# A change to a kernel

A Trainium2 kernel in Tile. Each change is traced through the code before it is run; then its result is given, and at the end why.

## The inputs

From the reference program:

~~~python
D_MODEL = 1024
BATCH = 1
SEQ = 2048
DEPTH = 1
ATTN_HEADS = 8
KV_HEADS = 2
Q_PER_KV = ATTN_HEADS // KV_HEADS
HEAD_DIM = 64
D_ATTN = ATTN_HEADS * HEAD_DIM
D_KV = KV_HEADS * HEAD_DIM
WINDOW = 128
BLOCK = 128
NUM_BUCKETS = 32
MAX_DISTANCE = 128
D_SSM = 512
SSM_GROUP = 16
N_SSM_GROUPS = D_SSM // SSM_GROUP
SSM_STATE = 64
N_DIRS = 2
N_BRANCHES = 2
EPS = 1e-6
NEG_INF = -1e30
D_IN = D_ATTN + 2 * D_KV + D_ATTN + 2 * D_SSM + N_BRANCHES * D_MODEL
SPLITS = (D_ATTN,
          D_ATTN + D_KV,
          D_ATTN + 2 * D_KV,
          2 * D_ATTN + 2 * D_KV,
          2 * D_ATTN + 2 * D_KV + D_SSM,
          2 * D_ATTN + 2 * D_KV + 2 * D_SSM)
D_MIX = D_MODEL
ATTN_HEADS_2 = 4
QK_NOPE_DIM = 128
QK_ROPE_DIM = 64
QK_HEAD_DIM = QK_NOPE_DIM + QK_ROPE_DIM
V_HEAD_DIM = 128
ATTN_WIDTH = ATTN_HEADS_2 * V_HEAD_DIM
Q_LORA_RANK = 256
KV_LORA_RANK = 128
ROPE_THETA = 10000.0
Q_BLOCK = 128
LRU_WIDTH = D_MIX - ATTN_WIDTH
LRU_HEADS = 4
CONV_WIDTH = 4
LRU_C = 8.0
def setup_inputs(seed=0):
    out = dict(first_inputs(seed))
    for name, value in second_inputs(seed + 1).items():
        if name != "x":
            out[name + "_2"] = value
    return out
def setup_inputs(seed=0):
    import zlib
    import numpy as np
    out = dict(_drawn_inputs(seed))
    spreads = {}
    factors = {'norm_gain': 5.748,
     'b_gate': 8.0,
     'attn_sink': 8.0,
     'ssm_a_re': 64.0,
     'ssm_a_im': 2.793,
     'ssm_log_dt': 2.903,
     'ssm_b_re': 3.746,
     'ssm_b_im': 3.616,
     'ssm_c_re': 3.399,
     'ssm_c_im': 3.391,
     'b_glu': 8.0,
     'norm1_g_2': 3.147,
     'q_a_norm_2': 7.001,
     'kv_a_norm_2': 4.613,
     'q_norm_2': 8.0,
     'k_norm_2': 8.0,
     'lru_ba_2': 28.549,
     'lru_bx_2': 20.953,
     'attn_out_norm_2': 11.848,
     'lru_out_norm_2': 11.089,
     'b_router_group_2': 17.292,
     'b_router_expert_2': 20.927,
     'conv_b_2': 2.756,
     'norm2_g_2': 4.729}
    for name, (base, spread) in spreads.items():
        noise = np.random.default_rng([zlib.crc32(name.encode()), seed]).standard_normal(out[name].shape)
        drawn = base * np.exp(spread * noise) if base else spread * noise
        out[name] = __import__('jax').numpy.asarray(drawn.astype(out[name].dtype))
    for name, factor in factors.items():
        out[name] = (out[name] * factor).astype(out[name].dtype)
    return out
~~~

## The kernel

This version passes the check below. Parts that the changes do not touch are left out, as marked.

~~~python
import itertools
from contextlib import ExitStack
import numpy as np
import concourse.bass as bass
import concourse.bacc as bacc
import concourse.tile as tile
from concourse import mybir
from concourse.bass_utils import run_bass_kernel_spmd
F32 = mybir.dt.float32
F32R = mybir.dt.float32r
BF16 = mybir.dt.bfloat16
I32 = mybir.dt.int32
AF = mybir.ActivationFunctionType
OP = mybir.AluOpType
PSUM = bass.MemoryType.PSUM
DRAM = bass.MemoryType.DRAM
P = 128
S = 2048
D = 1024
NT = S // P
EPS = 1e-6
TWO_PI = 6.283185307179586
def f32(ap):
    return ap.bitcast(F32)
def dap(t, offset, ap):
    return bass.AP(tensor=t.tensor, offset=t.offset + offset, ap=ap)
class Kernel:
# ... lines 28 to 34 stand in the diff
    AHEAD = 3
    BANKS = {"p1": dict(fm=2, mm=3, po=1, tr=2),
             "p235": dict(mm=2, pj=1, tr=2, pq=2, pk=1)}
    def __init__(self, tc, a, out, dbg=None, stages=None):
        self.tc, self.nc, self.a, self.out, self.dbg, self.stages = tc, tc.nc, a, out, dbg or {}, stages
    def split(self, src, hi, lo, scale=None, act=True):
        nc = self.nc
        if not act:
            nc.vector.tensor_scalar(hi, src, 1.0 if scale is None else scale, None, op0=OP.mult)
            nc.vector.scalar_tensor_tensor(lo, src, 1.0 if scale is None else scale, f32(hi), op0=OP.mult, op1=OP.subtract)
        elif scale is None:
            nc.scalar.copy(hi, src)
            nc.vector.tensor_tensor(lo, src, f32(hi), OP.subtract)
        else:
            nc.scalar.activation(hi, src, AF.Copy if isinstance(scale, float) else AF.Identity, scale=scale)
            nc.vector.scalar_tensor_tensor(lo, src, scale, f32(hi), op0=OP.mult, op1=OP.subtract)
    def mm3(self, ps, lh, ll, rh, rl, start, stop):
        mm = self.nc.tensor.matmul
        mm(ps, lh, rh, start=start, stop=False)
        mm(ps, lh, rl, start=False, stop=False)
        mm(ps, ll, rh, start=False, stop=stop)
    def rsqrt(self, y, v, pool, n, tag):
# ... lines 57 to 59 left out
        for _ in range(3):
# ... lines 61 to 64 left out
        for s in c[:3]:
# ... lines 66 to 70 left out
            nc.vector.scalar_tensor_tensor(y, t, float(-3.0 * s * s), y, op0=OP.add, op1=OP.mult)
    def build(self):
        tc, nc = self.tc, self.nc
        with ExitStack() as ctx:
            self.cst = cst = ctx.enter_context(tc.tile_pool(name="cst", bufs=1, reuse_waits="tile"))
            self.dr = ctx.enter_context(tc.tile_pool(name="dr", bufs=1, space=DRAM))
            from concourse.masks import make_identity
# ... lines 78 to 83 stand in the diff
            self.zT = self.dram("zT", (1024, S))
            self.tgT = self.dram("tgT", (2048, S))
            self.g_d = self.dram("g_d", (32, P, 2, 2, 17 * 16))
            self.we_d = self.dram("we_d", (32, P, 2, 2, P))
            self.k_d = self.dram("k_d", (32, 2, 16, 496))
            self.attT = self.dram("attT", (512, S))
            self.yT = self.dram("yT", (512, S))
            self.hs_d = self.dr.tile([8, P, 2, 1024], F32, name="hs_d")
            self.bias_d = self.dram("bias_d", (8, P, 512))
            self.mod_d = self.dram("mod_d", (6, D))
            self.ssmT = self.dram("ssmT", (512, S))
            self.mT = self.dram("mT", (D, S))
# ... lines 96 to 104 left out
            self.ones = cst.tile([P, 1], F32, name="ones")
# ... lines 106 to 112 left out
    def psum(self, ctx, **banks):
        self.banks = banks
        self.ps = ctx.enter_context(self.tc.tile_pool(name="ps", bufs=1, space=PSUM, reuse_waits="tile"))
    def pool(self, ctx, name, side="left"):
        return ctx.enter_context(self.tc.tile_pool(name=name, bufs=1, side=side, reuse_waits="tile"))
    def bank(self, use):
        return self.ps.tile([P, 512], F32, name=use, tag=use, bufs=self.banks[use])
    def mmps(self):
        return self.bank("mm")
    def trps(self):
        return self.bank("tr")
    def dram(self, name, shape):
        if name in self.dbg:
            return self.dbg[name]
        return self.dr.tile(list(shape), F32, name=name)
    def p1(self):
        tc, nc, a = self.tc, self.nc, self.a
        pool = self.pool
# ... lines 131 to 136 stand in the diff
            nc.sync.dma_start(gain, a["norm_gain"][0].rearrange("(k p) -> p k", p=P))
            bg = wp.tile([P, 16], F32, name="bg")
            nc.sync.dma_start(bg, a["b_gate"][0].rearrange("(k p) -> p k", p=P))
            nc.vector.tensor_scalar(bg, bg, 0.5, None, op0=OP.mult)
            def wload(c0, pool=wp):
                w = wp.tile([P, 8, P], F32, name="w", bufs=2)
                nc.sync.dma_start(w, w_in[:, c0:c0 + P].rearrange("(k p) n -> p k n", p=P))
                wh = pool.tile([P, 8, P], F32R, name="wh", bufs=2)
                wl = pool.tile([P, 8, P], F32R, name="wl", bufs=2)
                self.split(w, wh, wl)
                return wh, wl
            def unit(w, h, t, evac):
                pm = self.bank("fm")
                ts = slice(t % 2 * 512, t % 2 * 512 + 512)
# ... lines 151 to 155 left out
                def f(t, pm):
                    o = ev()
                    nc.scalar.copy(o, pm)
                    nc.sync.dma_start(dst[r0:r0 + P, t * 512:(t + 1) * 512], o)
                return f
            def ev_silu(dst, r0):
                def f(t, pm):
                    o = ev()
                    nc.scalar.activation(o, pm, AF.Tanh, scale=0.5)
                    nc.vector.scalar_tensor_tensor(o, o, 1.0, pm, op0=OP.add, op1=OP.mult)
                    nc.sync.dma_start(dst[r0:r0 + P, t * 512:(t + 1) * 512], o)
                return f
            def ev_gate(dst, j):
                def f(t, pm):
                    o = ev()
                    nc.scalar.activation(o, pm, AF.Tanh, bias=bg[:, j:j + 1], scale=0.5)
                    nc.sync.dma_start(dst[j * P:(j + 1) * P, t * 512:(t + 1) * 512], o)
# ... lines 173 to 179 stand in the diff
            rest = [(1792 + j * P, ev_silu(self.zT, 512 + j * P)) for j in range(4)]
            rest += [(2304 + j * P, ev_gate(self.tgT, j)) for j in range(16)]
            with ExitStack() as c1:
                B = half(pool(c1, "hb"))
                H = (A, A, B, B)
                with ExitStack() as c2:
                    t0 = pool(c2, "as", "right")
# ... lines 187 to 189 left out
                    ws = [wload(c0, p) for (c0, _), p in zip(qkvz, (wp, wp, w0, w0))]
                    for c in range(4):
                        for w, (_, f) in zip(ws, qkvz):
# ... lines 193 to 208 left out
                tiles(rest[:self.FILL0])
                with ExitStack() as c2:
                    up, mo = pool(c2, "up", "right"), pool(c2, "mo", "right")
                    u = self.u_load(up, wp, w_in)
                    for q in range(12):
# ... lines 214 to 238 stand in the diff
                debt += first
                with tc.manual_schedule(engines={mybir.EngineType.PE, mybir.EngineType.Activation}):
                    for cost in itertools.chain([0.0], main):
                        debt += ratio * cost
                        while debt > 0.0:
                            c = next(fill, None)
                            if c is None:
                                debt = min(debt, 1.0)
# ... lines 247 to 259 stand in the diff
                self.attn_setup(kp)
                self.attn_bias_load(kp)
                weave(self.attn_stream(pool(c1, "ap", "right")), self.RATIO, 15.0)
            with ExitStack() as c1:
                sp = pool(c1, "sp", "right")
                self.s5_setup(sp)
                weave(self.s5_stream(sp), self.RATIO2, 10.0)
                for _ in fill:
                    pass
            with ExitStack() as c1:
                bw = pool(c1, "bw", "right")
                self.wsm = self.branch_weights(bw, "w_branch_ssm")
# ... lines 272 to 291 stand in the diff
            for k in range(4):
                nc.sync.dma_start(y[:, k], self.yT[k * P:(k + 1) * P, ts])
            z = gp.tile([P, 4, 512], F32, name="z2", bufs=2)
            nc.sync.dma_start(z, self.zT[512:, ts].rearrange("(k p) t -> p k t", p=P))
            yh = gp.tile([P, 4, 512], F32R, name="yh", bufs=2)
            yl = gp.tile([P, 4, 512], F32R, name="yl", bufs=2)
            for k in range(4):
                self.split(y[:, k], yh[:, k], yl[:, k])
            for j in range(4):
# ... lines 301 to 360 stand in the diff
        for i in range(4):
# ... lines 362 to 370 left out
            xs.append(t)
        ts = slice(c % 2 * 512, c % 2 * 512 + 512)
# ... lines 373 to 377 left out
    def u_load(self, up, wp, w_in):
        nc = self.nc
        uh = up.tile([P, 8, 512], F32R, name="uh")
        ul = up.tile([P, 8, 512], F32R, name="ul")
# ... lines 382 to 386 left out
    def u_columns(self, u, wp, A, B):
        nc = self.nc
        uh, ul = u
        for i, h in enumerate((A, B)):
            for s in range(8):
                pm = self.bank("fm")
                for k in range(8):
                    self.mm3(pm, h[k][:, 0, s::8], h[k][:, 1, s::8], uh[:, k], ul[:, k], k == 0, k == 7)
                o = wp.tile([P, 512], F32, name="ev", bufs=3)
                nc.scalar.copy(o, pm)
                for j in range(2):
                    nc.sync.dma_start(self.u_d[64 * i:64 * i + 64, 15 - s - 8 * j, :], o[j::2])
    def trig(self, pool, turns, cos, sin, tag):
        nc = self.nc
        shape = list(turns.shape)
        big = 1.5 * 2.0 ** 23
        n = pool.tile(shape, F32, name=f"trn_{tag}", tag=f"{tag}_t", bufs=1)
# ... lines 404 to 412 stand in the diff
        nc.scalar.activation(t, x, AF.Tanh, scale=scale * 0.5)
# ... lines 414 to 416 left out
    def exp_wide(self, pool, x):
        nc = self.nc
        sh = list(x.shape)
        n, r, e = (pool.tile(sh, F32, name=f"xw{i}", tag=f"xw{i}", bufs=1) for i in range(3))
# ... lines 421 to 430 left out
    def s5_tables(self, cb):
        tc, nc, a = self.tc, self.nc, self.a
        cst = self.cst
# ... lines 434 to 440 left out
        with tc.tile_pool(name="cb0", bufs=1, reuse_waits="tile") as c0:
# ... lines 442 to 481 left out
            nc.vector.tensor_tensor(self.Dd, self.ident[:16, None, :16].to_broadcast([16, 32, 16]),
                                    dcol[:, :, None].to_broadcast([16, 32, 16]), OP.mult)
            T = lambda n: c0.tile([P, 64], F32, name=n)
            rdT, tuT, crT, ciT = T("rdT"), T("tuT"), T("crT"), T("ciT")
            for src, dst in ((rd, rdT), (tu, tuT), (cr, crT), (ci, ciT)):
                two = c0.tile([64, 2, 64], F32, name="two", bufs=1)
                nc.vector.tensor_copy(two, src[:, None, :].to_broadcast([64, 2, 64]))
                pt = self.trps()
                nc.tensor.transpose(pt[:, :64], two.rearrange("p a b -> p (a b)"), self.ident[:64, :64])
                nc.vector.tensor_copy(dst, pt[:, :64])
            self.exp_small(c0, self.r16, rdT, 16.0, "r16")
            nc.vector.tensor_scalar(self.f16[:, :32], tuT[:, :32], 16.0, None, op0=OP.mult)
            nc.vector.tensor_scalar(self.f16[:, 32:], tuT[:, 32:], -16.0, None, op0=OP.mult)
# ... lines 495 to 500 stand in the diff
            for d in range(2):
                sl = slice(32 * d, 32 * d + 32)
                X = c0.tile([P, 32, 17], F32, name="X")
                M = c0.tile([P, 32, 17], F32, name="M")
                eb = ex[:, d:d + 1, :].to_broadcast([P, 32, 17])
                nc.vector.tensor_tensor(X, rdT[:, sl, None].to_broadcast([P, 32, 17]), eb, OP.mult)
                self.exp_small(c0, M, X, 1.0, "pw")
                X = c0.tile([P, 32, 17], F32, name="X")
                nc.vector.tensor_tensor(X, tuT[:, sl, None].to_broadcast([P, 32, 17]), eb, OP.mult)
                self.trig(c0, X, self.Ar[:, sl], self.Ai[:, sl], "pw")
                nc.vector.tensor_tensor(self.Ar[:, sl], self.Ar[:, sl], M, OP.mult)
                nc.vector.tensor_tensor(self.Ai[:, sl], self.Ai[:, sl], M, OP.mult)
                BR = c0.tile([P, 32, 16], F32, name="BR")
# ... lines 514 to 547 left out
    def s5_group_consts(self, cb, g):
# ... lines 549 to 553 left out
        sh = [P, 2, 17, 16]
# ... lines 555 to 563 left out
        sh = [P, 2, 16, 16]
# ... lines 565 to 571 left out
        pt = self.trps()
# ... lines 573 to 612 left out
    def attn_setup(self, kp):
# ... lines 614 to 620 left out
        with tc.tile_pool(name="ks", bufs=1, side="right", reuse_waits="tile") as t0:
            for c in range(2):
                for kv in range(2):
                    k2 = t0.tile([P, 1024], F32, name="k2", bufs=4)
                    src = self.qkvT[512 + kv * 64:576 + kv * 64, c * 1024:(c + 1) * 1024]
# ... lines 626 to 633 left out
        pt = self.trps()
# ... lines 635 to 639 left out
    def attn_stream(self, ap):
        units = [(n, kv) for n in range(16) for kv in range(2)]
        live = {}
        order = ["t0", "x0", "s0", "x1", "t1", "x2", "s1", "v0", "x3", "t2", "s2", "v1", "s3", "v2"]
# ... lines 644 to 665 left out
    def attn_load(self, ap, n, kv):
# ... lines 667 to 669 left out
            zt = self.zt = ap.tile([P, 4, P], F32, name="zt", bufs=2)
            for k in range(2):
                nc.sync.dma_start(zt[k * 64:k * 64 + 64], self.zT[k * 256:k * 256 + 256, n * P:(n + 1) * P].rearrange("(j p) t -> p j t", p=64))
        q2 = ap.tile([P, 4, P], F32, name="q2", bufs=2)
        src = self.qkvT[kv * 256:kv * 256 + 256, n * P:(n + 1) * P].rearrange("(j p) t -> p j t", p=64)
# ... lines 675 to 682 left out
    def attn_scores(self, ap, u, j):
# ... lines 684 to 687 left out
        kv, W, k0, s, m = u["kv"], u["W"], u["k0"], u["s"], u["m"]
        h = kv * 4 + j
        pm = self.mmps()
# ... lines 691 to 710 left out
    def attn_turn(self, ap, u, kt):
# ... lines 712 to 714 left out
        pt = self.trps()
# ... lines 716 to 719 left out
        self.split(pt, th, tl)
    def attn_values(self, ap, u, kt):
        nc = self.nc
        n, kv = u["n"], u["kv"]
        if kv == 0 and kt == 0:
            self.po = self.bank("po")
        po, last = self.po, kt == u["nk"] - 1
        b = (n - 1 + u["j0"] + kt) % 4
        self.mm3(po, self.vh[b][:, kv], self.vl[b][:, kv], u["th"][kt], u["tl"][kt], kv == 0 and kt == 0, kv == 1 and last)
        if kv == 1 and last:
            o = u["zt"]
            nc.vector.tensor_tensor(o, po.rearrange("p (j t) -> p j t", j=4), o, OP.mult)
            for k in range(2):
# ... lines 733 to 743 stand in the diff
        self.xh = [sp.tile([P, 2, 2, 130], F32R, name=f"xh{i}") for i in range(2)]
        self.xl = [sp.tile([P, 2, 2, 130], F32R, name=f"xl{i}") for i in range(2)]
# ... lines 746 to 748 left out
    def s5_stream(self, sp):
        live = {}
        for i in range(19):
            a, r, o, f = live.get(i), live.get(i - 1), live.get(i - 2), live.pop(i - 3, None)
            if i < 16:
                a = live[i] = self.s5_load(sp, i)
                yield 0.4
# ... lines 756 to 780 left out
            if r:
                self.s5_states(r)
                yield 0.86
            if o:
                self.s5_output(sp, o, 1)
                yield 1.3
            yield from turn()
    def s5_load(self, sp, b):
        nc = self.nc
        G0 = 2 * b
        u = dict(b=b, uh=[], ul=[], uf=[], we=[])
        sh = [P, 2, 2, P]
        fv = self.f16.rearrange("p (d g) -> p d g", d=2)[:, :, G0:G0 + 2]
        rv = self.r16.rearrange("p (d g) -> p d g", d=2)[:, :, G0:G0 + 2]
        flat = self.flat
        for n in ("ang", "cos", "sin", "dec", "E", "Z", "rt"):
            u[n] = sp.tile(sh, F32, name=n, bufs=2)
        nc.gpsimd.tensor_tensor(u["ang"], fv[:, :, :, None].to_broadcast(sh), self.kk[:, None, None, :].to_broadcast(sh), OP.mult)
        self.trig(sp, flat(u["ang"]), flat(u["cos"]), flat(u["sin"]), "rot")
        dec = u["dec"]
        nc.scalar.copy(dec, rv[:, :, :, None].to_broadcast(sh))
        nc.vector.memset(dec[:, 0, :, 0:1], 0.0)
        nc.vector.memset(dec[:, 1, :, 127:128], 0.0)
        if b == 0:
            self.s5_u(sp, 0)
        for i in range(2):
            g = G0 + i
            we = sp.tile([P, 2, 2, P], F32, name="we", bufs=3)
            nc.sync.dma_start(we, self.we_d[g])
            c0 = (g % 8) * 16
            pu = self.trps()
            ug = sp.tile([P, 16, 16], F32, name="ug", bufs=2)
            nc.gpsimd.tensor_copy(ug, self.ub[:, :, c0:c0 + 16])
            for h in range(2):
                nc.tensor.transpose(pu[:, h * P:(h + 1) * P], ug[:, 8 * h:8 * h + 8].rearrange("p s c -> p (s c)"), self.ident)
            uh = sp.tile([P, 2, P], F32R, name="uh", bufs=6)
            ul = sp.tile([P, 2, P], F32R, name="ul", bufs=6)
            uf = sp.tile([P, 2, P], F32, name="uf", bufs=2)
            nc.vector.tensor_copy(uf, pu[:, :256].rearrange("p (h k) -> p h k", h=2))
            self.split(uf, uh, ul)
            for n, t in (("uh", uh), ("ul", ul), ("uf", uf), ("we", we)):
                u[n].append(t)
        if b % 4 == 3 and b < 15:
            self.s5_u(sp, b // 4 + 1)
        return u
    def s5_u(self, sp, q):
        self.ub = sp.tile([P, 16, P], F32, name="ub", bufs=1)
        self.nc.sync.dma_start(self.ub, self.u_d[:, :, P * q:P * q + P])
    def s5_ends(self, u, i):
        pe = self.mmps()
        for d in range(2):
            for h in range(2):
                self.nc.tensor.matmul(pe[:, d * P:(d + 1) * P], u["we"][i][:, d, h], u["uf"][i][:, h], start=h == 0, stop=h == 1)
        self.nc.scalar.copy(u["E"][:, :, i], pe[:, :256].rearrange("p (d k) -> p d k", d=2))
# ... lines 835 to 847 stand in the diff
        nc.vector.tensor_tensor_scan(Zf[:, :256], df[:, :256], tf[:, :256], 0.0, op0=OP.mult, op1=OP.add)
        nc.vector.tensor_tensor_scan(Zf[:, 256:][:, ::-1], df[:, 256:][:, ::-1], tf[:, 256:][:, ::-1], 0.0, op0=OP.mult, op1=OP.add)
    def s5_states(self, u):
# ... lines 851 to 859 stand in the diff
        for d in range(2):
            o = 1 - d
            self.split(rt[:, d], xh[:, d, :, o:o + P], xl[:, d, :, o:o + P])
    def s5_output(self, sp, u, i):
        nc = self.nc
        b = u["b"]
        xh, xl = self.xh[b % 2], self.xl[b % 2]
        if b % 4 == 0 and i == 0:
            self.yb = sp.tile([P, 16, P], F32, name="yb", bufs=1)
        g = 2 * b + i
        T = sp.tile([P, 2, 2, 256], F32R, name="T", bufs=2)
        for j in range(2):
            for h in range(2):
                nc.sync.dma_start(f32(T[:, j, h]), dap(self.k_d, (g * 2 + j) * 16 * 496 + h * 128, [[16, 8], [496, 16], [1, 256]]))
        G = sp.tile([P, 2, 2, 272], F32R, name="G", bufs=2)
        nc.sync.dma_start(f32(G), self.g_d[g])
        uh, ul = u["uh"][i], u["ul"][i]
        py = self.bank("po")
        for h in range(2):
            self.mm3(py[:, :256], uh[:, h], ul[:, h], T[:, 0, h], T[:, 1, h], h == 0, False)
        for d in range(2):
            j = 16 * (1 - d)
            self.mm3(py[:, :256], xh[:, d, i, d:d + P], xl[:, d, i, d:d + P], G[:, 0, d, j:j + 256], G[:, 1, d, j:j + 256], False, d == 1)
        c0 = (g % 8) * 16
        nc.scalar.copy(self.yb[:, :, c0:c0 + 16], py[:, :256].rearrange("p (t c) -> p t c", c=16))
    def s5_turn(self, sp, c):
        nc = self.nc
        pt = self.trps()
        for i in range(4):
            nc.tensor.transpose(pt[:, i * P:(i + 1) * P], self.yb[:, 4 * c + i, :], self.ident)
# ... lines 890 to 898 left out
        nc.scalar.activation(s, s, AF.Tanh, scale=0.7978845608028654)
# ... lines 900 to 906 left out
    def modulation(self, mo, q):
        nc, a = self.nc, self.a
        if q == 0:
            c = self.modc = mo.tile([P, 8], F32, name="c")
            t = mo.tile([P, 8], F32, name="ct")
            nc.sync.dma_start(c, a["c_2"].rearrange("o (k p) -> p (o k)", p=P))
            nc.scalar.activation(t, c, AF.Tanh, scale=0.5)
            nc.vector.scalar_tensor_tensor(c, t, 1.0, c, op0=OP.add, op1=OP.mult)
            nc.vector.tensor_scalar(c, c, 0.5, None, op0=OP.mult)
        c = self.modc
        qs = slice(q * 512, (q + 1) * 512)
        acc = mo.tile([P, 512], F32, name="acc", bufs=1)
        for k in range(8):
            w = mo.tile([P, 512], F32, name="wa", bufs=5)
            nc.sync.dma_start(w, a["w_ada_2"][0, k * P:(k + 1) * P, qs])
            if k == 0:
                nc.vector.tensor_scalar(acc, w, c[:, 0:1], None, op0=OP.mult)
            else:
                nc.vector.scalar_tensor_tensor(acc, w, c[:, k:k + 1], acc, op0=OP.mult, op1=OP.add)
        row = mo.tile([1, 512], F32, name="row", bufs=1)
        nc.sync.dma_start(row, a["b_ada_2"][:, qs])
        pm = self.bank("po")
        nc.tensor.matmul(pm[:1], self.ones, acc, start=True, stop=True)
        nc.vector.tensor_tensor(row, row, pm[:1], OP.add)
        nc.sync.dma_start(self.mod_d[q // 2:q // 2 + 1, q % 2 * 512:q % 2 * 512 + 512], row)
    def load_split(self, pool, src, k, n, tag, scale=None, sbufs=2, stage=None):
        nc = self.nc
        wh = pool.tile([P, k, n], F32R, name=f"{tag}h")
        wl = pool.tile([P, k, n], F32R, name=f"{tag}l")
        for i in range(k):
            w = pool.tile([P, n], F32, name=f"{tag}s", bufs=sbufs) if stage is None else pool.tile([P, D], F32, name="st", tag=stage, bufs=5)[:, :n]
            nc.sync.dma_start(w, src[i * P:(i + 1) * P, :])
            self.split(w, wh[:, i], wl[:, i], scale=None if scale is None else scale[:, i:i + 1])
        return wh, wl
    def p235(self):
        tc, nc, a = self.tc, self.nc, self.a
        V = nc.vector
        with ExitStack() as ctx:
            cr, cm = ctx.enter_context(ExitStack()), ctx.enter_context(ExitStack())
            op, om = self.pool(cr, "op", "right"), self.pool(cm, "om")
            t = lambda nm, *w, dt=F32, bufs=1: (om if nm in ("woh", "wol", "mf", "x", "mh", "ml", "gn") else op).tile([P, *w], dt, name=nm, bufs=bufs)
            wh, wl = t("woh", 8, D, dt=F32R), t("wol", 8, D, dt=F32R)
# ... lines 949 to 1007 left out
            ws = {}
# ... lines 1009 to 1052 left out
            with tc.manual_schedule(engines={mybir.EngineType.PE}):
                main(16)
                self.rope_tables(op, om)
                for n in range(NT + 2):
                    T, L, O = (tiles.get(n - i) if 0 <= n - i < NT else None for i in range(3))
# ... lines 1058 to 1086 left out
    def row_bcast(self, pool, src, offset, n, name, bufs=1):
# ... lines 1088 to 1094 left out
    def rope_tables(self, pp, om):
        nc, a = self.nc, self.a
        self.cos = pp.tile([P, NT, 32], F32, name="rcos")
        self.sin = pp.tile([P, NT, 32], F32, name="rsin")
        pi = pp.tile([P, NT], I32, name="pi")
# ... lines 1100 to 1103 left out
        sh = [P, NT, 32]
        x, n = om.tile([P, 2, NT, 32], F32, name="ang", tag="x", bufs=4).rearrange("p a n j -> a p n j")
# ... lines 1106 to 1113 left out
        nc.scalar.activation(self.cos, x, AF.Sin, scale=0.5)
        nc.vector.tensor_tensor(self.cos, self.cos, self.cos, OP.mult)
        nc.vector.tensor_scalar(self.cos, self.cos, -2.0, 1.0, op0=OP.mult, op1=OP.add)
    def mla_weights(self, op):
# ... lines 1118 to 1129 left out
        for i in range(3):
# ... lines 1131 to 1133 left out
            hi, lo = ((x[:, i] for x in self.wq) if i < 2 else (x[:, 0] for x in self.wkv))
# ... lines 1135 to 1142 left out
        pm = self.bank("pj")
# ... lines 1144 to 1161 left out
        pt = self.trps()
# ... lines 1163 to 1220 left out
    def mla_out(self, op, n, st, i):
        nc = self.nc
        qn, kvt, ro = (st[k] for k in ("qn", "kvt", "ro"))
        ts = slice(n * P, n * P + P)
        dst = (self.qnT, self.knT, None)[i]
        pt = self.trps()
        for h in range(4):
            src = qn[:, h, :P] if i == 0 else kvt[:, h, :P] if i == 1 else ro[:, 2 * h:2 * h + 2].rearrange("p a b -> p (a b)")
# ... lines 1229 to 1235 left out
        for half in range(2):
# ... lines 1237 to 1267 left out
        for _ in self.lru_next:
# ... lines 1269 to 1295 left out
        tag, bufs = tags.pop(0)
        tags.append((tag, bufs))
        return pool.tile([P, 512], F32, name="rota", tag=tag, bufs=bufs)
    def lru_split(self, dst, src, eng):
        f = self.lru_stage().rearrange("p (k n) -> p k n", k=src.shape[1])
        self.nc.sync.dma_start(f, src)
        hi, lo = dst
# ... lines 1303 to 1317 left out
        (wh, wl), (hh, hl) = self.lru_w[h, i], self.lru_h[c % 2]
# ... lines 1319 to 1323 left out
        col = lambda nm, src: self.col_load(lp, src, 0, 4, nm)
        self.cb = col("cb", a["conv_b_2"])
        self.cw = [self.col_load(lp, a["conv_w_2"], i * 512, 4, f"cw{i}") for i in range(4)]
# ... lines 1327 to 1331 left out
        e, z, z2, acc = t("le"), t("lz"), t("lz2"), t("lacc")
# ... lines 1333 to 1345 left out
        nc.vector.scalar_tensor_tensor(acc, acc, 2.0, lam, op0=OP.mult, op1=OP.add)
        self.c4 = t("c4")
        nc.vector.tensor_scalar(self.c4, acc, -4.0, None, op0=OP.mult)
        pi = self.lp[1].tile([P, 512], I32, name="posi", tag="lgs")
# ... lines 1350 to 1353 left out
        self.gw = {}
        for nm, key in (("a", "lru_wa_2"), ("x", "lru_wx_2")):
# ... lines 1356 to 1362 left out
        col = lambda x: x[:, h:h + 1]
# ... lines 1364 to 1387 left out
        nc.scalar.activation(ra, pa, AF.Tanh, bias=col(self.ba), scale=0.5)
        pi = self.bank("pk")
        self.mm3(pi, self.gw["x"][0][:, h], self.gw["x"][1][:, h], xh, xl, True, True)
        ri = t("ri")
        nc.scalar.activation(ri, pi, AF.Tanh, bias=col(self.bx), scale=0.5)
        V.tensor_scalar(ra, ra, 1.0, col(self.c4), op0=OP.add, op1=OP.mult)
# ... lines 1394 to 1396 left out
        nc.scalar.activation(ra, ra, AF.Tanh, scale=0.5)
# ... lines 1398 to 1414 left out
        nc.scalar.activation(s, s, AF.Tanh, scale=0.7978845608028654)
# ... lines 1416 to 1423 left out
        self.sp = [self.pool(self.sc, "msp")] * 2
# ... lines 1425 to 1433 left out
        self.sm = {}
# ... lines 1435 to 1457 left out
        self.sm[i] = self.mla_scores(self.sp[i if i < 2 else 2 + i % 2], i, qc, self.kv[h], self.q.pop(i))
    def mla_head(self, kp, h):
        nc = self.nc
        KN = [kp.tile([P, S], F32R, name=f"kn{i}") for i in "hl"]
        KR = [kp.tile([P, S], F32R, name=f"kr{i}") for i in "hl"]
# ... lines 1463 to 1494 left out
    def mla_scores(self, sp, u, qc, kv, q):
        nc = self.nc
        KN, KR, _ = kv
        qh, ql, qr = q
        scale = 192 ** -0.5
        ap, sc = self.ap[0], []
        for i in range(4):
# ... lines 1502 to 1504 left out
            W = qc * 512 + (i + 1) * P
# ... lines 1506 to 1515 left out
            nm = ap.tile([P, 1], F32, name="nm", bufs=3)
# ... lines 1517 to 1528 left out
        po = self.bank("pj")
        last = 4 * qc + 3
# ... lines 1531 to 1545 left out
        out = ap.tile([P, 512], F32, name="mo")
# ... lines 1547 to 1550 left out
        rt = ctx.enter_context(tc.tile_pool(name="rt2", bufs=1))
# ... lines 1552 to 1568 left out
    def p6(self):
        tc, nc, a = self.tc, self.nc, self.a
        V = nc.vector
        with tc.tile_pool(name="qp", bufs=1, reuse_waits="tile") as qp:
# ... lines 1573 to 1680 left out
        nm, ge, gs = t("nm", 1), t("ge", 8), t("gs", 1)
# ... lines 1682 to 1694 left out
        nc.scalar.activation(d, d, AF.Tanh, scale=0.5)
# ... lines 1696 to 1719 left out
        wr, wl = t("wr2", 2, dt=F32R), t("wl2", 2)
# ... lines 1721 to 1728 left out
        A = rp.tile([P, 3, w], F32R, name=f"A{w}", bufs=2)
# ... lines 1730 to 1763 left out
        for src, dst in ((self.sidx, self.lsidx), (self.roww, self.lroww)):
# ... lines 1765 to 1796 left out
    def p8(self):
        with ExitStack() as ctx:
            self.ew = ctx.enter_context(self.tc.tile_pool(name="ew", bufs=1, reuse_waits="tile"))
            ep = ctx.enter_context(self.tc.tile_pool(name="ep", bufs=1, reuse_waits="tile"))
# ... lines 1801 to 1884 left out
    def gather(self, ep, col, idx=None, tag="xg"):
# ... lines 1886 to 1902 left out
        pm = xtn = None
# ... lines 1904 to 1913 left out
            sh = ep.tile([P, 2, P], F32R, name="sh", bufs=2)
# ... lines 1915 to 1958 left out
~~~

## The check

Each version is built for the chip and then run in the instruction-level simulator with its race detector on. The run must end, and the outputs must be finite and agree with the reference within bounds. A version can fail by a data race, a semaphore race, a deadlock, NaN or inf, wrong values, a read of memory that it has not written, or a refusal by the build. The simulator fills memory that was never written with NaN and refuses most reads of bytes that still belong to an earlier tile. Tile gives a tile its slot at its first write; tiles of one tag take their slots in the order in which the code first writes them, while other ready work may be reordered; a deadlock over slots is found when the kernel is built.

## Change 1, to the kernel above

~~~diff
--- before.py
+++ after.py
@@ -28,7 +28,8 @@
     FILL0 = 10
     FILL = 12
     RATIO = 0.7
-    RATIO2 = 0.75
+    RATIO2 = 0.67
+    EARLY = 1
     SHARE = 14
     SHARE2 = 14
     LATE = 15.5
@@ -78,6 +79,8 @@
             self.ident = cst.tile([P, P], F32, name="ident")
             make_identity(nc, self.ident)
             self.f16 = cst.tile([P, 64], F32, name="f16")
+            self.quarter = cst.tile([P, 1], F32, name="quarter")
+            nc.vector.memset(self.quarter, np.pi / 2)
             self.r16 = cst.tile([P, 64], F32, name="r16")
             self.qkvT = self.dram("qkvT", (768, S))
             self.u_d = self.dram("u_d", (P, 16, 512))
@@ -131,6 +134,7 @@
         w_in = a["w_in"][0]
         x = a["x"][0]
         with ExitStack() as ctx:
+            ha = pool(ctx, "ha")
             cw = ctx.enter_context(ExitStack())
             wp = pool(cw, "wp")
             gain = wp.tile([P, 8], F32, name="gain")
@@ -173,7 +177,6 @@
                 return f
             def half(pool):
                 return [pool.tile([P, 2, 1024], F32R, name=f"h{k}") for k in range(8)]
-            ha = pool(cw, "ha")
             A = half(ha)
             qkvz = [(j * P, ev_copy(self.qkvT, j * P)) for j in range(6)]
             qkvz += [(768 + j * P, ev_silu(self.zT, j * P)) for j in range(4)]
@@ -214,25 +217,31 @@
                         self.modulation(mo, q)
                     self.u_columns(u, wp, A, B)
                     tiles(rest[self.FILL0:self.FILL])
-            def filler(A):
+            def filler():
+                todo = rest[self.FILL:]
+                last = len(todo) - 1
+                order = [(i, t) for i in range(2, last - 1) for t in (0, 1)]
+                pair = lambda i: [(i, 0), (i + 1, 0), (i, 1), (i + 1, 1)]
+                order = pair(0) + order + pair(last - 1)
+                ws = {}
                 for t0 in (0, 2):
-                    if t0:
-                        A = half(ha)
+                    for n, (i, t) in enumerate(order):
+                        for j in (i, i + 1):
+                            if j <= last and j not in ws:
+                                ws[j] = wload(todo[j][0])
+                        if t0 and (i, t) in ((last - 1, 1), (last, 1)):
+                            self.wat_load(wp, A, 2 * (i - last + 1))
+                        pm = self.bank("fm")
+                        ts = slice(t * 512, t * 512 + 512)
+                        w = ws[i]
                         for k in range(8):
-                            nc.sync.dma_start(f32(A[k]), self.hs_d[k])
-                        yield 4.0
-                    todo = rest[self.FILL:]
-                    w = wload(todo[0][0])
-                    for i, (_, f) in enumerate(todo):
-                        nw = wload(todo[i + 1][0]) if i + 1 < len(todo) else None
-                        for t in (t0, t0 + 1):
-                            pm = self.bank("fm")
-                            ts = slice(t % 2 * 512, t % 2 * 512 + 512)
+                            self.mm3(pm, w[0][:, k], w[1][:, k], A[k][:, 0, ts], A[k][:, 1, ts], k == 0, k == 7)
+                            yield 0.65
+                        todo[i][1](t0 + t, pm)
+                        if t0 == 0 and i == last:
                             for k in range(8):
-                                self.mm3(pm, w[0][:, k], w[1][:, k], A[k][:, 0, ts], A[k][:, 1, ts], k == 0, k == 7)
-                                yield 2.0 if t == 2 and i == 0 else 0.65
-                            f(t, pm)
-                        w = nw
+                                nc.sync.dma_start(f32(A[k][:, :, ts]), self.hs_d[k, :, :, ts])
+                    ws = {}
             debt = 0.0
             def weave(main, ratio, first=0.0):
                 nonlocal debt
@@ -247,13 +256,11 @@
                                 break
                             debt -= c
             def late():
-                yield from filler(A)
+                yield from filler()
                 cw.close()
                 bp = self.bp = pool(ctx, "bp")
-                self.gw = self.glu_weights(bp)
-                self.wat = self.branch_weights(bp, "w_branch_attn", False)
-                yield 10.0
-                yield from self.first_branch(bp)
+                yield from self.first_branch(bp, A)
+                self.gw = self.glu_weights(bp, A)
             fill = late()
             with ExitStack() as c1:
                 kp = pool(c1, "kp", "right")
@@ -272,20 +279,28 @@
                 with ExitStack() as c2:
                     self.glu(pool(c2, "gp", "right"), self.gw)
                 self.branches(pool(c1, "bq", "right"), self.bp)
-    def glu_weights(self, gp):
+    def wat_load(self, wp, A, k0):
+        for k in (k0, k0 + 1):
+            w = wp.tile([P, D], F32, name="wat", tag="w", bufs=2)
+            self.nc.sync.dma_start(w, self.a["w_branch_attn"][0, k * P:(k + 1) * P, :])
+            for h in range(2):
+                a = A[2 * k + h][:, :, :512]
+                self.split(w[:, h * 512:h * 512 + 512], a[:, 0], a[:, 1], act=False)
+        self.wat = [lambda k, j, i=i: A[2 * k + j // 4][:, i, j % 4 * P:j % 4 * P + P] for i in range(2)]
+    def glu_weights(self, gp, A):
         nc, a = self.nc, self.a
-        w = gp.tile([P, 4, 512], F32, name="wg")
-        nc.sync.dma_start(w, a["w_glu"][0].rearrange("(k p) n -> p k n", p=P))
-        wh = gp.tile([P, 4, 512], F32R, name="wgh")
-        wl = gp.tile([P, 4, 512], F32R, name="wgl")
-        self.split(w, wh, wl, act=False)
+        w = [A[4 + k][:, :, 512:] for k in range(4)]
+        for k in range(4):
+            f = gp.tile([P, 512], F32, name="f", bufs=2)
+            nc.sync.dma_start(f, a["w_glu"][0, k * P:(k + 1) * P])
+            self.split(f, w[k][:, 0], w[k][:, 1], act=False)
         bg = gp.tile([P, 4], F32, name="bglu")
         nc.sync.dma_start(bg, a["b_glu"][0].rearrange("(k p) -> p k", p=P))
         nc.vector.tensor_scalar(bg, bg, 0.5, None, op0=OP.mult)
-        return wh, wl, bg
+        return w, bg
     def glu(self, gp, w):
         nc = self.nc
-        wh, wl, bg = w
+        w, bg = w
         for t in range(4):
             ts = slice(t * 512, t * 512 + 512)
             y = gp.tile([P, 4, 512], F32, name="y2", bufs=2)
@@ -301,60 +316,74 @@
                 pm = self.bank("tr")
                 js = slice(j * P, j * P + P)
                 for k in range(4):
-                    self.mm3(pm, wh[:, k, js], wl[:, k, js], yh[:, k], yl[:, k], k == 0, k == 3)
+                    self.mm3(pm, w[k][:, 0, js], w[k][:, 1, js], yh[:, k], yl[:, k], k == 0, k == 3)
                 g = gp.tile([P, 512], F32, name="gg", bufs=3)
                 nc.scalar.activation(g, pm, AF.Tanh, bias=bg[:, j:j + 1], scale=0.25)
                 nc.vector.scalar_tensor_tensor(g, g, 1.0, z[:, j], op0=OP.add, op1=OP.mult)
                 nc.gpsimd.tensor_tensor(g, g, y[:, j], OP.mult)
                 nc.sync.dma_start(self.ssmT[js, ts], g)
-    def branch_weights(self, bp, n, act=True):
+    def branch_weights(self, bp, n):
         nc = self.nc
         wh = bp.tile([P, 4, D], F32R, name="wbh")
         wl = bp.tile([P, 4, D], F32R, name="wbl")
         for k in range(4):
             w = bp.tile([P, D], F32, name="wb", bufs=1)
             nc.sync.dma_start(w, self.a[n][0, k * P:(k + 1) * P, :])
-            self.split(w, wh[:, k], wl[:, k], act=act)
-        return wh, wl
-    def branch_operand(self, bp, nm, src, scale, t, bufs, act=True):
-        hi = bp.tile([P, 4, 512], F32R, name=nm + "h", bufs=bufs)
-        lo = bp.tile([P, 4, 512], F32R, name=nm + "l", bufs=bufs)
+            self.split(w, wh[:, k], wl[:, k])
+        return [lambda k, j, w=w: w[:, k, j * P:j * P + P] for w in (wh, wl)]
+    def branch_operand(self, bp, nm, src, scale, t, bufs, place=None):
+        if place is None:
+            hi = bp.tile([P, 4, 512], F32R, name=nm + "h", bufs=bufs)
+            lo = bp.tile([P, 4, 512], F32R, name=nm + "l", bufs=bufs)
+            place = [(hi[:, k], lo[:, k]) for k in range(4)]
+            act = True
+        else:
+            act = False
         for k in range(4):
             f = bp.tile([P, 512], F32, name="f", bufs=2)
             self.nc.sync.dma_start(f, src[k * P:k * P + P, t * 512:t * 512 + 512])
-            self.split(f, hi[:, k], lo[:, k], scale=scale, act=act)
-        return hi, lo
-    def branch_tile(self, bp, i, t, j, w, x, bufs, use="mm"):
-        g = bp.tile([P, 512], F32, name=f"g{i}", bufs=bufs)
+            self.split(f, *place[k], scale=scale, act=act)
+        return place
+    def branch_tile(self, bp, i, t, j, w, x, bufs, use="mm", tag=""):
+        g = bp.tile([P, 512], F32, name=f"g{i}{tag}", bufs=bufs)
         self.nc.sync.dma_start(g, self.tgT[i * D + j * P:i * D + j * P + P, t * 512:t * 512 + 512])
-        js = slice(j * P, j * P + P)
         pm = self.bank(use)
         for k in range(4):
-            self.mm3(pm, w[0][:, k, js], w[1][:, k, js], x[0][:, k], x[1][:, k], k == 0, k == 3)
+            self.mm3(pm, w[0](k, j), w[1](k, j), *x[k], k == 0, k == 3)
             yield 0.65
         self.nc.vector.scalar_tensor_tensor(g, g, 1.0, pm, op0=OP.add, op1=OP.mult)
         yield g
-    def first_branch(self, bp):
-        x = self.branch_operand(bp, "at", self.attT, 0.5, 0, 1, False)
-        yield 5.0
+    def first_branch(self, bp, A):
         self.first = []
-        for j in range(8):
-            steps = self.branch_tile(bp, 0, 0, j, self.wat, x, 8, "fm")
-            for s in steps:
-                if isinstance(s, float):
-                    yield s
-                else:
-                    self.first.append(s)
+        for t in range(self.EARLY):
+            x = self.branch_operand(bp, "at", self.attT, 0.5, t, 1, [(A[k][:, 0, 512:], A[k][:, 1, 512:]) for k in range(4)])
+            yield 5.0
+            for j in range(8):
+                steps = self.branch_tile(bp, 0, t, j, self.wat, x, 8 if t == 0 else 2, "fm", "" if t == 0 else "e")
+                for s in steps:
+                    if isinstance(s, float):
+                        yield s
+                    elif t == 0:
+                        self.first.append(s)
+                    else:
+                        self.nc.sync.dma_start(self.mT[j * P:j * P + P, t * 512:t * 512 + 512], s)
     def branches(self, bq, bp):
         nc = self.nc
         for t in range(4):
-            at = self.branch_operand((bp, bq)[t % 2], "at", self.attT, 0.5, t, 1) if t else None
+            at = self.branch_operand(bq, "at", self.attT, 0.5, t, 2) if t >= self.EARLY else None
             sm = self.branch_operand(bq, "sm", self.ssmT, 0.125, t, 2)
             for j in range(8):
-                m = list(self.branch_tile(bq, 0, t, j, self.wat, at, 4))[-1] if t else self.first[j]
+                out = self.mT[j * P:j * P + P, t * 512:t * 512 + 512]
+                if t == 0:
+                    m = self.first[j]
+                elif t < self.EARLY:
+                    m = bq.tile([P, 512], F32, name="g0", bufs=4)
+                    nc.sync.dma_start(m, out)
+                else:
+                    m = list(self.branch_tile(bq, 0, t, j, self.wat, at, 4))[-1]
                 n = list(self.branch_tile(bq, 1, t, j, self.wsm, sm, 4, "fm"))[-1]
                 nc.gpsimd.tensor_tensor(m, m, n, OP.add)
-                nc.sync.dma_start(self.mT[j * P:j * P + P, t * 512:t * 512 + 512], m)
+                nc.sync.dma_start(out, m)
     def norm_chunk(self, xp, x, c, gain, h):
         nc = self.nc
         xs = []
@@ -404,9 +433,8 @@
         nc.vector.tensor_scalar(n, turns, big, big, op0=OP.add, op1=OP.subtract)
         nc.vector.tensor_tensor(turns, turns, n, OP.subtract)
         nc.scalar.activation(sin, turns, AF.Sin, scale=TWO_PI)
-        nc.scalar.activation(cos, turns, AF.Sin, scale=TWO_PI / 2)
-        nc.vector.tensor_tensor(cos, cos, cos, OP.mult)
-        nc.vector.tensor_scalar(cos, cos, -2.0, 1.0, op0=OP.mult, op1=OP.add)
+        nc.scalar.activation(turns, turns, AF.Abs)
+        nc.scalar.activation(cos, turns, AF.Sin, scale=-TWO_PI, bias=self.quarter)
     def exp_small(self, pool, out, x, scale, tag):
         nc = self.nc
         t = pool.tile(list(x.shape), F32, name=f"exs_{tag}", tag=f"exs_{tag}", bufs=1)
@@ -495,6 +523,7 @@
             t = T("t16")
             nc.vector.tensor_scalar(t, self.f16, big, big, op0=OP.add, op1=OP.subtract)
             nc.vector.tensor_tensor(self.f16, self.f16, t, OP.subtract)
+            nc.vector.tensor_scalar(self.f16[:64], self.f16[:64], -1.0, None, op0=OP.mult)
             ex = c0.tile([P, 2, 17], F32, name="ex")
             nc.gpsimd.iota(ex[:, 0], pattern=[[1, 17]], base=0, channel_multiplier=0, allow_small_or_imprecise_dtypes=True)
             nc.gpsimd.iota(ex[:, 1], pattern=[[-1, 17]], base=16, channel_multiplier=0, allow_small_or_imprecise_dtypes=True)
@@ -733,11 +762,6 @@
                 nc.sync.dma_start(self.attT[k * 256:k * 256 + 256, n * P:(n + 1) * P].rearrange("(j p) t -> p j t", p=64), o[k * 64:k * 64 + 64])
     def s5_setup(self, sp):
         nc = self.nc
-        J = sp.tile([P, P], F32, name="J")
-        nc.vector.memset(J, 0.0)
-        nc.vector.tensor_scalar(J[:64, 64:], self.ident[:64, :64], -1.0, None, op0=OP.mult)
-        nc.vector.tensor_copy(J[64:, :64], self.ident[64:, 64:])
-        self.J = J
         kk = sp.tile([P, P], F32, name="kk")
         nc.gpsimd.iota(kk, pattern=[[1, P]], base=0, channel_multiplier=0, allow_small_or_imprecise_dtypes=True)
         self.kk = kk
@@ -835,13 +859,14 @@
     @staticmethod
     def flat(t):
         return t.rearrange("p d g k -> p (d g k)")
+    def s5_swap(self, out, x, sin):
+        for o, i in ((0, 64), (64, 0)):
+            self.nc.vector.tensor_tensor(self.flat(out)[o:o + 64], self.flat(x)[i:i + 64], self.flat(sin)[i:i + 64], OP.mult)
     def s5_scan(self, u):
         nc = self.nc
         flat = self.flat
         E, Z, rt = u["E"], u["Z"], u["rt"]
-        pj = self.mmps()
-        nc.tensor.matmul(pj, self.J, flat(E), start=True, stop=True)
-        nc.vector.tensor_tensor(flat(rt), pj, flat(u["sin"]), OP.mult)
+        self.s5_swap(rt, E, u["sin"])
         nc.gpsimd.tensor_tensor(E, E, u["cos"], OP.mult)
         nc.vector.tensor_tensor(rt, rt, E, OP.add)
         df, Zf, tf = flat(u["dec"]), flat(Z), flat(rt)
@@ -851,9 +876,7 @@
         nc = self.nc
         flat = self.flat
         b, Z, rt = u["b"], u["Z"], u["rt"]
-        pj = self.mmps()
-        nc.tensor.matmul(pj, self.J, flat(Z), start=True, stop=True)
-        nc.vector.tensor_tensor(flat(rt), pj, flat(u["sin"]), OP.mult)
+        self.s5_swap(rt, Z, u["sin"])
         nc.gpsimd.tensor_tensor(Z, Z, u["cos"], OP.mult)
         nc.vector.tensor_tensor(rt, Z, rt, OP.subtract)
         xh, xl = self.xh[b % 2], self.xl[b % 2]
~~~

### Trace

1. Hunks in order.
   - RATIO2 becomes 0.67 and EARLY = 1 is added.
   - `quarter` [P,1] is added in `cst` and memset to pi/2.
   - `ha` opens in `ctx` before `cw`, so it outlives `wp`.
   - `filler` is rewritten: pair order, dictionary `ws`, A reloaded by column halves, `wat_load` through tag `w`. Its weights still use `wh`/`wl` with bufs=2, and its banks use `fm`=2.
   - `late` drops the 10.0 yield and calls `glu_weights(bp, A)` last.
   - GLU and attention branch weights and the first operand are placed in A.
   - `branch_tile`, `first_branch` and `branches` take lambdas and `place`.
   - `trig` uses Abs and a biased Sin.
   - `f16[:64]` is negated.
   - J is removed and `s5_swap` replaces its two matmuls.

2. `trig`: `turns` is within [-0.5, 0.5]. The new cos is sin(pi/2 - 2pi|t|), with an argument in [-pi/2, pi/2], and equals cos(2pi t). Abs overwrites `turns`. In the printed callers X and `ang` are not read afterwards. `quarter` is written by the memset before `s5_tables` needs it. Calls to `trig` with 64 partitions, if any stand in lines 442 to 481, are not printed and cannot be judged against the 128-row bias.

3. `s5_swap` sign: the old J has J[i,64+i] = -1 and J[64+i,i] = 1. So out[i] = E[64+i] and out[64+i] = -E[i], each then times sin. The new code gives out[0:64] = E[64:]·sin[64:] and out[64:] = E[:64]·sin[:64]. With `f16[:64]` negated, sin[:64] is minus the old value, and cos is even. The results match, because `tuT` holds the same rows twice through `two`.

4. `s5_swap` operands: both SBUF inputs start at partition 64, or both at 0. That is one quadrant, so the Vector hang that the Trainium skill describes under "Two Vector instructions with no wait between them" has no instruction of its first kind here. `E` is overwritten by GpSimd only after these reads, and Tile orders that pair. Removing J frees two `mm` uses per block.

5. `filler` coverage: `rest` has 4 + 16 = 20 entries, `todo` has 8, `last` = 7. The order is (0,0),(1,0),(0,1),(1,1), then i = 2..5 with both t, then (6,0),(7,0),(6,1),(7,1). All 16 units appear once per pass.

6. A reload: after (7,0) the columns 0:512 are reloaded from `hs_d`. The earlier t=0 readers, (6,0) among them, have been traced. After (7,1) the other half follows. In pass two `wat_load` runs at (6,1) for k=0,1 and at (7,1) for k=2,3. It writes A[0..7][:, :, :512] after the last t=0 unit (7,0). The operand goes to A[0..3][:, :, 512:] and the GLU weights to A[4..7][:, :, 512:], so the regions are disjoint.

7. Weight slots, pass one. At (0,0) weights 0 and 1 load and fill both `wh` slots. At (1,0) the loop `for j in (i, i + 1)` finds 2 missing and calls `wload`, which writes a third `wh` tile. Its slot is that of weight 0, which (0,1) still reads. Can this complete? `split` writes `wh` with `nc.scalar.copy(hi, src)`. The manual schedule names both PE and Activation, so both follow the order of the code. The copy waits for the matmuls of (0,1). Those need the bank of (0,0), whose evacuation precedes the copy on ACT.

8. What stands on PE between that copy and (0,1)? `weave(..., self.RATIO, 15.0)` starts with debt 15. Steps cost 0.65: after 23 the debt is 0.05, so 24 run. These are all eight steps of (0,0), (1,0) and (0,1). No attention instruction is interleaved, hence no cycle in pass one. (1,1) needs the evacuation of (1,0), which follows the copy, and that is reachable. At (2,0), weight 3 takes the slot of weight 1, whose last reader (1,1) is already traced.

9. Middle trip: at (5,0), weight 6 takes weight 4's slot. At (6,0), weight 7 takes weight 5's slot. At (7,0) there is no j=8. All these old tiles are finished, so the end pair is harmless.

10. Pass two: `ws = {}`, and (0,0) loads 0 and 1 again into free slots. At (1,0) weight 2 is again split on ACT into the slot held until (0,1) ends. This occurs after 128 + 8 = 136 steps, about 88.4 of cost. The opening 15 is long spent. From there to the last matmul of (0,1) are 15 yields, 9.75 of filler. At ratio 0.7 that admits about 14 units of main cost.

11. Main work in that window: attention has `attn_turn` ending in `self.split(pt, th, tl)`, an ACT copy. It is followed by `attn_values`, whose PE matmuls read `u["th"][kt]`. The `order` list places t and v entries repeatedly in each unit, and 32 units run. If the window falls in attention, ACT holds [copy of weight 2] before [copy of th], and PE holds [values reading th] before [(0,1) matmuls]. Weight 2's copy waits for (0,1). PE order puts (0,1) behind values, values wait for th's copy, and ACT order puts that behind weight 2's copy. The cycle is closed.

12. Could the window miss dependent work? Attention's costs are not printed. If it lands in the S5 stream instead, `s5_load` splits on ACT, with PE readers later. Only a start aligned with the second opening debt of 10, or one after both streams end, would escape. The former needs a coincidence. The old code loaded only one weight ahead, when the previous reader was already traced.

13. Space in the last phase: `ha` 65536; `bp` 16384 + 4096 + 16; `bw` 36864; `bq` 32768 + 32768 + 4096 + 8192 + 8192 = 86016. The sum is 208912. The printed `cst` tiles (512 + 256 + 256 + 4 + 4) add 1032, giving 209944 against about 212,800. This fits by about 3 KB, with lines 96 to 112 unseen.

14. Weighing: the S5 algebra, A regions and branch placement hold. The pair order, combined with a lookahead of one over two slots, makes ACT wait for later PE work, and only pass one is shielded by the opening debt. The forecast is a cycle over the `wh` slot in pass two, found when the kernel is built. The residual doubts are the unprinted stream costs and the 64-partition question of step 2.

Verdict before the run: it deadlocks (chance of passing: 30 in 100).

### Result

The version deadlocked.

~~~text
DeadlockException: Deadlock detected!
Tile w_9183 (needed by I-9184, InstDMACopy from kernel.py::147) is waiting for a slot of tag 'w' (without tag= or offset=, a tile's tag is its name) of pool 'wp' (bufs=2); all of that tag's slots are held by w_8393, w_8883.
Tile q2_8641 (needed by I-8642, InstDMACopy from kernel.py::704) is waiting for a slot of tag 'q2' (without tag= or offset=, a tile's tag is its name) of pool 'ap' (bufs=2); all of that tag's slots are held by q2_8442, q2_8535.
Tile wh_8395 (needed by I-8397, InstTensorCopy from kernel.py::47) is waiting for a slot of tag 'wh' (without tag= or offset=, a tile's tag is its name) of pool 'wp' (bufs=2); all of that tag's slots are held by wh_8217, wh_8223.
Tile zt_8439 (needed by I-8440, InstDMACopy from kernel.py::701) is waiting for a slot of tag 'zt' (without tag= or offset=, a tile's tag is its name) of pool 'ap' (bufs=2); all of that tag's slots are held by zt_8011, zt_8234.
If the tiles on a line above must be live at the same time, raise bufs= for their tag or give some of them another tag.
  line 1978, in kernel: with tile.TileContext(nc, schedule_with_timeline_sim=True) as tc:
~~~

## Trying a fix

Steps 7, 10 and 11 found it. `wh_8395`, written by the copy at `kernel.py::47`, is the third weight. `wh_8217` and `wh_8223` are weights 0 and 1, still needed by (0,1) and (1,1). `w_9183`, `q2_8641` and `zt_8439` wait behind that cycle. Weight 2 must load after (0,1).

~~~diff
--- before.py
+++ after.py
@@ -228,5 +228,5 @@
                     for n, (i, t) in enumerate(order):
                         for j in (i, i + 1):
-                            if j <= last and j not in ws:
+                            if j <= last and j not in ws and (i, t) != (1, 0):
                                 ws[j] = wload(todo[j][0])
                         if t0 and (i, t) in ((last - 1, 1), (last, 1)):
~~~

Weight 2 now loads at (1,1), after (0,1) is traced, and weight 3 at (2,0), after (1,1). Every later load, including the first two of pass two, also replaces a weight whose readers are already traced, so two slots suffice and no space is added. What remains is a fault that the deadlock hid: the last phase has about 3 KB to spare, and `trig` now overwrites `turns` with its absolute value, which an unprinted caller might still need. Chance of passing: 80 in 100.

The patched version passed the check.

The run confirms the later load of weight 2 on the simulator; it was not run on a chip. The patch cures the fault. In both passes it still loads weight 2 one unit before (2,0) reads it, where the change loaded it three units before, which step 8 found safe in pass one. "Weight 2 must load after (0,1)" holds only for two slots: a third for `wh` and `wl` is another place to mend, if space allows. "What remains is a fault" proved false; its unprinted `trig` caller was a guess.

## Why change 1 failed

With two slots per tag and Activation and PE both held in code order, a weight split over an old one waits on ACT for the old one's last reader. If that reader is not yet traced, and PE has before it work that waits for an ACT instruction behind the split, neither engine can go on. In pass two the woven main work falls between the split of weight 2 and (0,1); in pass one the opening debt keeps it out. Before the change each weight finished both its `t` units before another was loaded over it, so every such reader was already traced.

On a chip. The build stops while the instructions are being ordered, so no program exists and nothing reaches a chip.

The trace in hindsight. The forecast was right, and steps 10 and 11 decided it. The recounts hold: 136 steps cost 88.4, and 15 yields make 9.75, which at ratio 0.7 admits about 13.9 units of main cost.

Step 11 rested on attention costs and bodies that are left out. In the message the oldest `zt` tile has a lower id than the weights that hold the slots, while pass one loads its first weight before any `zt`. That places the window in pass two, within attention, and settles step 12's doubt. It does not prove that the `th` copy is the exact link.

The patched version was built and its outputs agreed with the reference. So the space of step 13 sufficed, and the 64-partition question of step 2 did no harm that the check could see.

To carry over. When a loop order is changed so that a weight is revisited, check for each prefetch into a two-slot tag that the old tile's last reader is already traced. If it is not, look for other work woven between the two on engines held in code order, and repeat the check for each pass, because an opening allowance may shield only the first.
